# A change to a kernel

A Trainium2 kernel in Tile. Each change is traced through the code before it is run; then its result is given, and at the end why.

## The inputs

From the reference program:

~~~python
D_MODEL = 1024
BATCH = 1
SEQ = 1024
DEPTH = 2
DEC_BATCH = 1
DEC_SEQ = 32
PAST_LEN = 512
CHUNK = 64
N_A_LAYERS = DEPTH // 2
N_B_LAYERS = DEPTH - N_A_LAYERS
NH_A = 4
DK_A = 128
DV_A = 256
QK_A = NH_A * DK_A
V_A = NH_A * DV_A
CONV_W = 4
MLSTM_CHUNK = CHUNK
IN_A = 2 * QK_A + 2 * V_A + 2 * NH_A
NH_B = 16
NKV_B = 4
HD_B = 64
GQ_B = NH_B // NKV_B
KV_W = NKV_B * HD_B
N_PREV_CHUNKS = 8
BAND = N_PREV_CHUNKS * CHUNK
MAX_REL = 128
N_REL = 2 * MAX_REL + 1
D_FF = 4 * D_MODEL
ALPHA = (2 * DEPTH) ** 0.25
BETA = (8 * DEPTH) ** -0.25
LN_EPS = 1e-5
HEAD_NORM_EPS = 1e-6
kernel_name = 'yoco_mlstm_chunkband_stream_step'
~~~

The reference program's inputs, by name, type and shape:

~~~text
x_prompt: float32 [1, 1024, 1024]
x_sample: float32 [1, 32, 1024]
c_prompt: float32 [1, 1024]
c_sample: float32 [1, 1024]
state_conv: float32 [1, 1, 3, 1024]
state_C: float32 [1, 1, 4, 256, 128]
state_n: float32 [1, 1, 4, 128]
state_m: float32 [1, 1, 4]
cache_k: float32 [1, 512, 4, 64]
cache_v: float32 [1, 512, 4, 64]
w_ada: float32 [2, 1024, 6144]
b_ada: float32 [2, 6144]
ln_g: float32 [2, 2, 1024]
ln_b: float32 [2, 2, 1024]
w_in_a: float32 [1, 1024, 3080]
b_if_a: float32 [1, 8]
conv_w_a: float32 [1, 4, 1024]
conv_b_a: float32 [1, 1024]
mhn_g_a: float32 [1, 4, 256]
w_out_a: float32 [1, 1024, 1024]
w_ada_kv: float32 [1024, 2048]
b_ada_kv: float32 [2048]
w_kv: float32 [1024, 512]
w_q_b: float32 [1, 1024, 1024]
rel_bias_b: float32 [1, 16, 257]
w_out_b: float32 [1, 1024, 1024]
w_up: float32 [2, 1024, 4096]
w_down: float32 [2, 4096, 1024]
~~~

## The kernel

This version passes the check below. Parts that the changes do not touch are left out, as marked.

~~~python
from contextlib import ExitStack
import concourse.bass as bass
import concourse.tile as tile
from concourse import mybir
from concourse.masks import make_identity
from concourse._compat import with_exitstack
F32 = mybir.dt.float32
F32R = mybir.dt.float32r
AF = mybir.ActivationFunctionType
ALU = mybir.AluOpType
PSUM = bass.MemoryType.PSUM
DRAM = bass.MemoryType.DRAM
P = 128
D = 1024
KC = D // P
TP = 1024
# ... lines 17 to 28 left out
def segs(t0, n):
    out = []
    if t0 < TP:
        m = min(t0 + n, TP) - t0
        out.append((0, m, 0))
        if m < n:
            out.append((m, n - m, 1))
    else:
        out.append((0, n, 1))
    return out
class Flow:
    def __init__(self):
        self.tasks = []
    def add(self, gen, wait=0.0, now=False, carry=False):
        self.tasks.append([gen, next(gen) if now else wait, carry])
        return gen
    def tick(self, us=1.0):
        for t in list(self.tasks):
            t[1] -= us
            if t[1] <= 0:
                wait = next(t[0], self)
                if wait is self:
# ... lines 51 to 53 left out
    def finish(self, gen=None):
        for t in list(self.tasks):
            if gen is None or t[0] is gen:
                for _ in t[0]:
                    pass
                self.tasks.remove(t)
@with_exitstack
def trunk_kernel(ctx: ExitStack, tc: tile.TileContext, a, o):
# ... lines 62 to 64 left out
    dr = ctx.enter_context(tc.tile_pool(name="dram", bufs=1, space=DRAM))
    ring = ctx.enter_context(tc.tile_pool(name="ring", bufs=1, reuse_waits="tile"))
    def raw_tile(shape, name):
        return ring.tile(shape, F32, tag="raw", name=name, bufs=3)
# ... lines 69 to 71 left out
    def wtile(name, srcs, ncols=256, pool=None, eng=None, between=None):
        raw = raw_tile([P, 4, ncols], f"raw_{name}")
        for dst, src in srcs(raw):
            nc.sync.dma_start(dst, src)
        if pool is None:
            w = ring.tile([P, 2, 4, ncols], F32R, tag="wc", name=f"w_{name}", bufs=6)
# ... lines 78 to 86 left out
    def proj(ps, n, halves, j, mov):
        nk = 4 * len(halves)
        for k in range(nk):
# ... lines 90 to 94 left out
            nc.tensor.matmul(ps, wl, mov(0, k), start=False, stop=(k == nk - 1))
# ... lines 96 to 139 left out
    def nmt(name):
        return pa.tile([P, 512], F32, tag="nm", name=name, bufs=2)
    bank_n = [0]
    def bank(name):
        bank_n[0] += 1
        return (tpt, nmt, adat, mmt, tpt, nmt, mmt, mmt)[bank_n[0] % 8](name)
    def wc_tile(shape, name):
        return ring.tile(shape, F32, tag="wc", name=name, bufs=6)
# ... lines 148 to 251 left out
    def ada_fix(base, parts):
        for i, kind in parts:
# ... lines 254 to 259 left out
        for cnd in range(2):
# ... lines 261 to 284 left out
    def bias_table(tmp_f):
# ... lines 286 to 295 left out
        for h0 in range(0, 16, 4):
            yield 1.0
            nc.sync.dma_start(bias_d[h0:h0 + 4], bass.AP(e_d.tensor, e_d.offset + 640 * h0 + 63,
# ... lines 299 to 305 left out
        off = hl * UF + k * T + t0
        return U[:, off:off + n]
    def modulate(src, n, scale, shift, dst_h, dst_l, tmp, eng=None):
        nc.scalar.activation(dst_h, src, AF.Identity, bias=shift, scale=scale)
        if eng is None or eng is nc.gpsimd:
# ... lines 311 to 370 left out
    def neglogsig(dst, src):
        nc.scalar.activation(dst, src, AF.Abs)
        nc.scalar.activation(dst, dst, AF.Exp, scale=-1.0)
        nc.scalar.activation(dst, dst, AF.Ln, bias=1.0)
        nc.vector.scalar_tensor_tensor(dst, src, 0.0, dst, op0=ALU.min, op1=ALU.subtract)
# ... lines 376 to 383 left out
    def v_weight(h, half):
        def srcs(raw):
# ... lines 386 to 388 left out
            if h == 0:
                r.append((raw[:, :, 256:264], w_in[r0:r0 + 512, 3072:3080].rearrange("(k p) c -> p k c", p=P)))
# ... lines 391 to 408 left out
    def v_proj(h, after):
        ws = [v_weight(h, half) for half in range(2)]
        vts = []
        for t in range(NT):
# ... lines 413 to 415 left out
            vts.append(v_out(ps, h, t))
# ... lines 417 to 484 left out
    def qk_proj(h, after):
# ... lines 486 to 491 left out
        for j in range(2):
# ... lines 493 to 520 left out
            out.append(y)
# ... lines 522 to 537 left out
    def mlstm(h, qT, kT, vts):
# ... lines 539 to 545 left out
        live = {}
        def geo(c):
            return (CH, c * CH, c * CH) if c < NCK else (TS, TP + 3, TP)
        def scores(c):
            L, yo, to = geo(c)
            if c == NCK:
                cl = raw_tile([P, 2, P], f"cl_{h}")
                nc.sync.dma_start(cl, a["state_C"][0, 0, h].rearrange("(j p) k -> p j k", p=P))
                ps = tpt(f"clp_{h}")
                for j in range(2):
                    nc.tensor.transpose(ps[:, j * P:(j + 1) * P], cl[:, j], ident)
                c0 = A.tile([P, 258], F32, tag="ct", name=f"ct0_{h}", bufs=3)
                nc.vector.tensor_copy(c0[:, :256], ps[:, :256])
                nc.gpsimd.tensor_copy(c0[:, 256:257], n0c[:, h:h + 1])
                live["c0"] = c0
            W = A.tile([P, P], F32, tag="W", name=f"W_{h}_{c}", bufs=3)
            nc.scalar.activation(W[:L, :L], rc[:L, 0, to:to + L], AF.Exp, bias=ae[:L, c, h:h + 1])
            pst = tpt(f"S_{h}_{c}")
            nc.tensor.matmul(pst[:L, :L], kT[:, yo:yo + L], qT[:, yo:yo + L], start=True, stop=True)
            nc.tensor.transpose(pst[:L, 256:256 + P], kT[:, yo:yo + L], ident)
            sT = A.tile([P, P], F32, tag="sT", name=f"sT_{h}_{c}", bufs=2)
            nc.vector.tensor_mul(sT[:L, :L], pst[:L, :L], W[:L, :L])
            qc = None
            if c > 0:
                qc = A.tile([P, P], F32, tag="qc", name=f"qc_{h}_{c}", bufs=2)
                nc.gpsimd.tensor_mul(qc[:, :L], qT[:, yo:yo + L], rc[:, 1, to:to + L])
            kw = A.tile([P, P], F32, tag="kw", name=f"kw_{h}_{c}", bufs=2)
            nc.scalar.activation(kw[:L], pst[:L, 256:256 + P], AF.Copy, scale=W[:L, L - 1:L])
            live[c] = (sT, qc, kw)
        def values(c):
            L, yo, to = geo(c)
            sT, qc, kw = live[c]
            vt = vts[c]
            prev = live["c0"] if c == NCK else ct.get(c - 1)
            num = nmt(f"num_{h}_{c}")
            nc.tensor.matmul(num[:L, :257], sT[:L, :L], vt[:L, :257], start=True, stop=qc is None)
            if qc is not None:
                nc.tensor.matmul(num[:L, :257], qc[:, :L], prev[:, :257], start=False, stop=True)
            cu = nmt(f"cu_{h}_{c}")
            nc.tensor.matmul(cu[:, :257], kw[:L, :], vt[:L, :257], start=True, stop=True)
            cn = ct[c] = A.tile([P, 258], F32, tag="ct", name=f"ct_{h}_{c}", bufs=3)
            if prev is not None:
                nc.vector.scalar_tensor_tensor(cn[:, :257], prev[:, :257], albc[:, h, c:c + 1], cu[:, :257],
                                               op0=ALU.mult, op1=ALU.add)
            else:
                nc.vector.tensor_copy(cn[:, :257], cu[:, :257])
            slot = c % 3
            if slot == 0:
                live["sm"] = A.tile([P, 3, 8], F32, tag="sm", name=f"sm_{h}_{c}", bufs=2)
                if c + 3 > NCK:
                    nc.gpsimd.memset(live["sm"], 1.0)
            sm = live["sm"]
            st = A.tile([P, 6], F32, tag="st", name=f"st_{h}_{c}", bufs=3)
            nc.vector.bn_stats(st[:L], num[:L, :256])
            nc.vector.bn_aggr(sm[:L, slot, 0:2], st[:L])
            hn = live[c] = A.tile([P, 256], F32, tag="hn", name=f"hn_{h}_{c}", bufs=4)
            nc.scalar.copy(hn[:L], num[:L, :256])
            nc.scalar.copy(sm[:L, slot, 2:3], num[:L, 256:257])
            if slot == 2:
                scales(c - 2, sm)
# ... lines 606 to 642 left out
        for i in range(NT + 3):
            if i < NT:
                scores(i)
            if 1 <= i <= NT:
                values(i - 1)
# ... lines 648 to 667 left out
    for _ in xT[0]:
        pass
    for k in range(6, 8):
        ada_mm(k)
    vw.append(v_weight(0, 1))
# ... lines 673 to 675 left out
    for _ in uT[0]:
        pass
    flow.add(small_params(), SP)
    def next_u(bi, k):
        if bi < 2:
            if bi or k > 1:
                next(xT[bi + 1])
                next(uT[bi + 1])
            if k == KC - 1:
                for g in (xT[bi + 1], uT[bi + 1]):
                    for _ in g:
                        pass
# ... lines 688 to 694 left out
        room = ring.tile([P, 2112], F32, tag="wc", name="ada_room", bufs=6)
# ... lines 696 to 708 left out
    for h in range(1, NH):
# ... lines 710 to 716 left out
        qk.append(qk_proj(h, after_qk))
        vts.append(v_proj(h, tick))
# ... lines 719 to 737 left out
    units = [0]
# ... lines 739 to 743 left out
    def after_o():
        flow.tick()
        units[0] += 1
        if units[0] % 4 == 0:
            flow.add(split_heads(*TBS[units[0] // 4 - 1]))
# ... lines 749 to 755 left out
    class Halves:
        def __init__(self, tiles, t0=0, n=T):
# ... lines 758 to 760 left out
        def __getitem__(self, at):
            if at[1] == slice(None):
                return self.part(at[2].start, at[2].stop - at[2].start)
            k, t = at[1], at[2] if len(at) > 2 else slice(0, self.n)
            k0 = k.start if isinstance(k, slice) else k
            i = k0 // 4
            k = slice(k0 - 4 * i, k.stop - 4 * i) if isinstance(k, slice) else k - 4 * i
# ... lines 768 to 784 left out
    def make_layer(acc, pp, uo, cut=None):
        def mm(name):
            return pp(name)
        def modulate_cut(x, t0, n, gb, k, nm):
            tmp = tmp_t([P, 384], f"ut_{nm}")
            tiles = []
            off = 0
            while off < n:
                w = min(n - off, cut - (t0 + off) % cut)
                tiles.append((off, w))
# ... lines 795 to 805 left out
        def norm(ti, ni, nm, w, affine=True, after=None):
            t0, n = TBS[ti]
            x = acc[ti]
            def t2(name):
                return tmp_t([P, 2, n], f"{name}_{nm}")
            def halves(s, name):
                sr = tmp_t([P, 2, n], f"{name}r_{nm}", F32R)
                split(sr[:, 0], sr[:, 1], s[:, 0])
                return sr
            def total(sr, name):
                ps = mm(f"{name}_{nm}")
# ... lines 817 to 848 left out
            for i in range(0, KC, 2):
                nc.vector.tensor_mul(x[:, i:i + 2], x[:, i:i + 2], w2[:, 0:1].broadcast_to([P, 2, n]))
                for k in (i, i + 1):
                    if cut:
                        modulate_cut(x[:, k], t0, n, comb[:, ni, k], k, f"{nm}_{k}")
                        continue
                    for off, m, cnd in segs(t0, n):
                        tmp = tmp_t([P, 384], f"ut_{nm}_{k}_{off}")
# ... lines 857 to 871 left out
        def pieces(t0, n):
# ... lines 873 to 875 left out
            for ti, (b0, bn) in enumerate(TBS):
                lo, hi = max(t0, b0), min(t0 + n, b0 + bn)
                if hi > lo:
                    out.append((lo - t0, hi - lo, acc[ti][:, :, lo - b0:hi - b0]))
# ... lines 880 to 921 left out
        def add_gated(ti, ps, gate, fc):
            for off, m, cnd in segs(*TBS[ti]):
                x = acc[ti][:, fc, off:off + m]
                nc.vector.scalar_tensor_tensor(x, ps[:, off:off + m], gate[:, fc, cnd:cnd + 1], x,
                                               op0=ALU.mult, op1=ALU.add)
        def add_gated_at(t0, n, ps, gate, fc):
            for off, m, x in pieces(t0, n):
                for o, mm_, cnd in segs(t0 + off, m):
                    xs = x[:, fc, o:o + mm_]
                    nc.vector.scalar_tensor_tensor(xs, ps[:, off + o:off + o + mm_], gate[:, fc, cnd:cnd + 1], xs,
                                                   op0=ALU.mult, op1=ALU.add)
        def out_proj(groups, order, wsrc, mov, gate, after_tb, nm, width=None, after_pr=None):
            for gi, grp in enumerate(groups):
                ws = {pr: [wsrc(pr, half) for half in range(2)] for pr in grp}
                for ti in order:
                    n = TBS[ti][1]
                    nn = n if width is None else width[ti]
                    for pr in grp:
                        for j in range(2):
                            ps = mm(f"op_{nm}_{2 * pr + j}_{ti}")
# ... lines 942 to 946 left out
                    if gi == len(groups) - 1:
                        after_tb(ti)
        return mm, norm, norm_out, out_proj, gain_shift, add_gated_at
    QN = T // 4
# ... lines 951 to 974 left out
    def mlp7(L):
# ... lines 976 to 978 left out
        hd = [[dr.tile([7, P, kg, 2, QN], F32, name=f"hd{l}_{g}_{tp}") for tp in range(2)]
# ... lines 980 to 997 left out
        def h_place(pb, tp):
            g = [i for i, (p0, kg) in enumerate(GRP) if p0 <= pb][-1]
            return hd[g][tp][:, :, pb - GRP[g][0]].rearrange("f p l t -> p f (l t)")
        def h_forms(pb, tp, H):
# ... lines 1002 to 1009 left out
            dst = h_place(pb, tp)
            nc.vector.tensor_sub(H[:, 4:6], H[:, 0:3:2], bass.AP(H.tensor, H[:, 1].offset, [H.ap[0], [-QN, 2], [1, QN]]))
            split(hl[:, :, 0], hl[:, :, 1], H[:, 1:5])
            nc.sync.dma_start(dst[:, 0:4], hl.bitcast(F32).rearrange("p f l t -> p f (l t)"))
# ... lines 1014 to 1017 left out
            nc.sync.dma_start(dst[:, 4:7], hm.bitcast(F32).rearrange("p f l t -> p f (l t)"))
# ... lines 1019 to 1069 left out
        def forms(src, kg, nm):
            raw = []
            for i in range(2):
                r = raw_tile([P, kg, 256], f"rdn_{nm}_{i}")
                nc.sync.dma_start(r, src(i))
                raw.append(r)
            out = []
            def pair():
                w = ring.tile([P, 2, 2, kg, P], F32R, tag="wc", name=f"wf_{nm}_{len(out)}", bufs=6)
# ... lines 1079 to 1087 left out
            s1, s2, s3, s4 = (tmp_t([P, kg, P], f"s{i}_{nm}") for i in range(4))
# ... lines 1089 to 1133 left out
        units = [(g, m, [(tp0,), (tp1,)] if g + m == 0 else [(tp0, tp1)]) for g in range(len(grps)) for m in range(4)]
        def dn_forms(i):
            g, m, _ = units[i]
            p0, kg = GRP[g]
            return forms(lambda s_: w_dn[p0 * 256:(p0 + kg) * 256, m * 256:(m + 1) * 256].rearrange(
                "(k s p) c -> s p k c", s=2, p=P)[s_], kg, f"d{l}_{i}")
        seq = L.seq
        jobs = [(n, tp) for n, (pb, tps) in enumerate(seq) for tp in tps]
        makers = [lambda pb=pb: up_forms(pb) for pb, _ in seq] + [lambda i=i: dn_forms(i) for i in range(len(units))]
        preps, got = {}, {}
        def prep(n):
            if n < len(makers):
                preps[n] = makers[n]()
                next(preps[n])
        def advance(n, i):
            if n + 1 in preps and i in (0, 1, 3, 5):
                got[n + 1] = next(preps[n + 1])
# ... lines 1151 to 1160 left out
        def h_load(g, c, hl=None):
            src = hpl[4 * order_p[g] + c]
            if hl is not None:
# ... lines 1164 to 1169 left out
        def dn_plain(g, fc, t0, n):
            ps = mm(f"dn{l}_{g}_{fc}_{t0}")
            proj(ps[:, :n], n, [w_plain(g, fc // 2)], fc % 2, lambda hl, k: hs_p[g, k](hl, t0, n))
            L.add(t0, n, ps, L.gate, fc)
# ... lines 1174 to 1185 left out
        next(tf)
        next(tf)
        rest = L.first[3:]
        for j, pb in enumerate(rest):
            for f in range(2):
# ... lines 1191 to 1197 left out
                    exts[tp1] = ring.tile([P, 2, KG, QN], F32R, tag="wc", name=f"exu_{l}", bufs=6)
# ... lines 1199 to 1202 left out
                for n in {2: (1,), 3: (1,), 4: (1,), 5: (1,), 6: (1,), 7: (1,), 8: (0,), 9: (0,), 11: (0, 2),
                          12: (2,), 13: (2, 0)}.get(at, ()):
                    if n < 2:
                        next(tfs[n], None)
                    else:
                        got[0] = next(preps[0])
# ... lines 1209 to 1214 left out
        def fill(g, into, most=99):
            kg = GRP[g][1]
            while want and len(rooms.free) >= kg and most:
                most -= 1
                if g >= len(GRP) - 3:
                    late = g == len(GRP) - 1 or g == len(GRP) - 2 and len(into) < 10
                    rooms.free.sort(key=lambda r: any(r[0] is t for t in f4s[:3]) == late)
                tp, f = want.pop(0)
                into[tp, f] = rooms.load(hd[g][tp][f], kg)
        def unit(g, m, phases, ws, step, after):
            kg = GRP[g][1]
            for tps in phases:
                ps = {}
                for i, (w, f, b, c, q) in enumerate(PRODS):
# ... lines 1229 to 1241 left out
                    if tps is phases[-1]:
                        step(i)
        prep(1)
        got[0] = next(preps[0])
# ... lines 1246 to 1280 left out
        if not NW:
            assert not first_h
            L.down()
            for g in range(8):
                if g < 7:
                    for pr in range(4):
# ... lines 1287 to 1294 left out
                        for fc in (2 * pr, 2 * pr + 1):
                            for t0, n in TBS if g else blocks_p:
                                dn_plain(g, fc, t0, n)
                else:
                    for pr in range(4):
                        w_plain(g, pr)
                    for t0, n in L.blocks:
                        for fc in range(KC):
                            dn_plain(g, fc, t0, n)
# ... lines 1304 to 1311 left out
        with tc.manual_schedule(engines={mybir.EngineType.PE}):
            for i, (g, m, phases) in enumerate(units):
# ... lines 1314 to 1317 left out
                    rooms.add(ring.tile([P, KG, 2, QN], F32R, tag="wc", name=f"fx_w{l}", bufs=6))
# ... lines 1319 to 1340 left out
        for t0, n in L.blocks:
            for fc in range(KC):
                ps = mm(f"dn{l}_{fc}_{t0}")
                proj(ps[:, :n], n, [ws[fc // 2]], fc % 2, lambda hl, k: hs[k][:, hl, t0:t0 + n])
                L.add(t0, n, ps, L.gate, fc)
# ... lines 1346 to 1359 left out
    mm, norm, _, out_proj, _, add_gated_at = make_layer(acc, bank, uap)
# ... lines 1361 to 1379 left out
    h_cm.__exit__(None, None, None)
    def ada_some():
        yield from ada_cols(a["w_ada_kv"], 0, 96, 8, mm, tmp_t, ADA_B)
    def ada_rest():
        yield from ada_wide(a["w_ada"][1], 0, 48, 24, mm, tmp_t, wc_tile, ADA_W)
        yield from bias_table(tmp_t)
        yield from ada_wide(a["w_ada"][1], 3 * D, 72, 24, mm, tmp_t, wc_tile, ADA_W)
        yield from ada_wide(a["w_ada_kv"], D, 104, 8, mm, tmp_t, wc_tile, ADA_W)
        ada_fix(48, [(1, "sc"), (2, "g"), (4, "sc"), (5, "g")])
        ada_fix(96, [(1, "sc")])
        combine(1, lng(1), lnb(1), ada_part(1, 1), ada_part(1, 0))
        combine(2, lng(2), lnb(2), ada_part(1, 4), ada_part(1, 3))
    class L0:
        wups = wup0
        l, nw, pace, alloc, add, gate = 0, 0, 480, mm, add_gated_at, ada_part(0, 5)
        blocks = TBS
        pairs, quarters = (0, 1), (0, 1, 2, 3)
        first = FIRST
        seq = [(pb, (1,) if pb in FIRST else (0, 1)) for pb in SEQ]
        def u(hl, k, q):
            return uap(hl, k, q * QN, QN)
        def ready(i):
            flow.finish(norms[fwd[i]])
        def rows(k, n, hl):
            return U[:, hl * UF + k * T:hl * UF + (k + n) * T].rearrange("p (k t) -> p k t", t=T)
        def u4(hl, tp, kap, q):
            t0 = (2 * tp + q) * QN
            return L0.rows(4 * kap, 4, hl)[:, :, t0:t0 + QN]
        def strips(i):
            tp = L0.pairs[0]
            return L0.rows(2 * i % KC, 2, 2 * i // KC)[:, :, 2 * tp * QN:2 * (tp + 1) * QN]
        def half(c):
            return L0.rows(2 * c, 2, 0)
        def scratch(i):
            t = accp0.tile([P, 2, 2, KG, QN], F32R, tag=f"acc{i}", name=f"TF0_{i}")
            return [[t[:, n, hl] for hl in range(2)] for n in range(2)]
        def reload(m):
            i = m // 2
            if m % 2 == 0:
                acc["all"].tiles[i] = acc_half0(i, "ACX")
            k = m % 2 * 2
            nc.sync.dma_start(acc["all"].tiles[i][:, k:k + 2], xsp[3][:, 4 * i + k:4 * i + k + 2])
        def seven():
            norms["ada"] = flow.add(ada_some())
        def down():
            flow.finish(norms["ada"])
            norms["ada"] = flow.add(ada_rest(), carry=True)
        def after(blk):
            t0, n = blk
            ti = TBS.index(blk)
            flow.finish(norms["ada"])
            norms[ti] = flow.add(norm(ti, 1, f"n01_{ti}", W01[ti], False, lambda ti: acc_dma(
                xsp[1][:, :, t0:t0 + n], acc[ti], True)), now=NOW)
    mlp7(L0)
    qo_cm, QOT = [], []
    def qo(c):
        return QOT[c // 6][:, :, :, c % 6, :]
    wq = a["w_q_b"][0]
    for gi, grp in enumerate(((0, 1, 2), (3,))):
        ws = {pr: [wblock(f"q{pr}_{half}", wq, 512 * half, 256 * pr) for half in range(2)] for pr in grp}
        for ti, (t0, n) in enumerate(TBS):
            if gi == 0:
                flow.finish(norms[ti])
                if ti == 1:
                    flow.finish(norms[2])
                    acc_cm0.__exit__(None, None, None)
                qo_cm.append(tc.tile_pool(name=f"qo{ti}", bufs=1, reuse_waits="tile"))
                QOT.append(qo_cm[ti].__enter__().tile([P, 2, 2, 6 if ti < 2 else 5, 256], F32R, name=f"QO{ti}"))
                if ti == 2:
                    nc.vector.memset(qo(16)[:, :, :, 128:256].bitcast(F32), 0.0)
            for fc in [f for pr in grp for f in (2 * pr, 2 * pr + 1)]:
                g, r = fc // 2, 2 * (fc % 2)
                gp, e = g // 2, g % 2
                ps = mm(f"q_{fc}_{t0}")
                proj(ps[:, :n], n, ws[fc // 2], fc % 2, lambda hl, k: uap(hl, k, t0, n))
                for hd in range(2):
                    for off, m, cnd in segs(t0, n):
                        if cnd == 0:
                            dst = QOT[ti][:, e, gp, 0:m // 64, (r + hd) * 64:(r + hd + 1) * 64]
                            src = ps[64 * hd:64 * hd + 64, off:off + m].rearrange("p (c i) -> p c i", i=64)
# ... lines 1460 to 1466 stand in the diff
    up_cm.__exit__(None, None, None)
    NKEY = TP + 512 + TS
    kv_cm = tc.tile_pool(name="kv", bufs=1, side="right", reuse_waits="tile")
    kvp = kv_cm.__enter__()
    kk = [kvp.tile([P, 4, NKEY], F32R, name=f"k{i}") for i in range(2)]
    V = kvp.tile([P, 13, 256], F32, name="V")
    wkv = [[wblock(f"kv{pr}_{half}", a["w_kv"], 512 * half, 256 * pr) for half in range(2)] for pr in range(2)]
    KCOPY = [(nc.scalar.copy, nc.scalar.copy), (nc.vector.tensor_copy, nc.vector.tensor_copy)]
    def put_keys(src, m, pos, nm, wait=0.0):
        kd = [tmp_t([P, 256], f"kd{i}_{nm}", F32R) for i in range(2)]
        nc.scalar.copy(kd[0][:m], src)
        nc.vector.tensor_sub(kd[1][:m], src, kd[0][:m].bitcast(F32))
        yield wait
        ps = bank(f"kt_{nm}").rearrange("p (i b t) -> p i b t", i=2, b=2)
        for i in range(2):
            for b in range(2):
                nc.tensor.transpose(ps[:, i, b, :m], kd[i][:m, b * P:(b + 1) * P].bitcast(F32), ident[:m, :m])
        for i in range(2):
            for g0 in range(2):
                for half in range(2):
                    dst = kk[i][64 * half:64 * half + 64, g0::2, pos:pos + m]
                    KCOPY[i][half != g0](dst, ps[64 * g0:64 * g0 + 64, i, :, :m])
    ck, cv = a["cache_k"][0].rearrange("s g d -> s (g d)"), a["cache_v"][0].rearrange("s g d -> s (g d)")
    kvss = cp.tile([P, 2, KC, 2], F32, name="kvss")
    kvsc, kvsh = kvss[:, 0], kvss[:, 1]
    for cnd in range(2):
        nc.vector.tensor_mul(kvsc[:, :, cnd], lng(1), ada[:, 104:112, cnd])
        nc.vector.tensor_mul(kvsh[:, :, cnd], lnb(1), ada[:, 104:112, cnd])
        nc.vector.tensor_add(kvsh[:, :, cnd], kvsh[:, :, cnd], ada[:, 96:104, cnd])
    def kv_input(t):
        m = P if t < NT - 1 else TS
        cnd = 0 if t < NT - 1 else 1
        xr = raw_tile([P, KC, P], f"x1_{t}")
        nc.sync.dma_start(xr[:, :, :m], xsp[1][:, :, t * P:t * P + m])
        uk = ring.tile([P, 2, KC, P], F32R, tag="wc", name=f"uk_{t}", bufs=6)
        if m < P:
            nc.vector.memset(uk.bitcast(F32), 0.0)
        x = xr[:, :, :m]
        nc.gpsimd.tensor_mul(x, x, kvsc[:, :, cnd:cnd + 1].broadcast_to([P, KC, m]))
        nc.vector.tensor_add(x, x, kvsh[:, :, cnd:cnd + 1].broadcast_to([P, KC, m]))
        split(uk[:, 0, :, :m], uk[:, 1, :, :m], x)
        return uk
    uks = [kv_input(0), kv_input(1)]
    def cached_keys(t):
        cr = tmp_t([P, 256], f"ck_{t}")
        nc.sync.dma_start(cr, ck[t * P:(t + 1) * P])
        nc.sync.dma_start(V[:, 8 + t], cv[t * P:(t + 1) * P])
        yield 3.0
        yield from put_keys(cr, P, TP + t * P, f"c{t}", 2.0)
    at_cm = tc.tile_pool(name="attn", bufs=1, reuse_waits="tile")
    at = at_cm.__enter__()
    bias, sbias = [], []
    def bias_load(i):
        nb, ns = ((3, 0), (3, 0), (2, 1), (0, 3))[i]
        bt = ring.tile([P, 2112], F32, tag="wc", name=f"bias{i}", bufs=6)
        b3 = bt[:, :nb * 576].rearrange("p (b j) -> p b j", j=576) if nb else None
        for hd in range(2 if nb else 0):
            h0 = 2 * len(bias) + hd
            nc.sync.dma_start(b3[64 * hd:64 * hd + 64], bias_d[h0:h0 + 2 * nb - 1:2].rearrange("h i j -> i h j"))
        s3 = bt[:, nb * 576:nb * 576 + ns * 544].rearrange("p (b j) -> p b j", j=544) if ns else None
        for r in range(4 if ns else 0):
            h0 = 4 * len(sbias) + r
            nc.sync.dma_start(s3[32 * r:32 * r + 32],
                              bias_d[h0:h0 + 4 * ns - 3:4, :32, :544].rearrange("h i j -> i h j"))
        bias.extend(b3[:, j] for j in range(nb))
# ... lines 1532 to 1543 stand in the diff
            at.tile([P, 640], F32, tag="p", name=f"p_{nm}", bufs=4)
        if off:
            nc.gpsimd.memset(p[:, :off], 0.0)
        z = p[:, off:off + nk]
        w = parts[0][2]
        np_ = len(parts)
        nc.vector.tensor_tensor_reduce(out=z.rearrange("p (b w) -> p b w", b=np_), in0=s[:, :np_, :w],
                                       in1=bt.rearrange("p (b w) -> p b w", b=np_), op0=ALU.add, op1=ALU.min,
                                       scale=-0.125, scalar=3e38, accum_out=mx[:, 0:1])
        nc.scalar.activation(z, z, AF.Exp, bias=mx[:, 0:1], scale=-1.0, accum_out=mx[:, 1:2])
        return p, z
    def normalize(units, mx):
        n = len(units)
        nc.vector.reciprocal(mx[:, 2, :n], mx[:, 1, :n])
        for i, (_, z) in enumerate(units):
            nc.gpsimd.tensor_scalar(z, z, mx[:, 2, i:i + 1], 1.0, op0=ALU.mult, op1=ALU.mult)
    def transposed(ps_, wid, e, nm):
        nt = (wid + P - 1) // P
        nq = len(ps_) * P
        pt_sb = ring.tile([P, 5, 256], F32, tag="wc", name=f"pT_{nm}_{e}", bufs=6)
        for j0 in range(0, nt, 2):
            pt = psT.tile([P, 2, 256], F32, tag="pt", name=f"pt_{nm}_{e}_{j0}", bufs=3)
            js = range(j0, min(nt, j0 + 2))
            for j in js:
                kp = min(P, wid - j * P)
                for pr in range(len(ps_)):
                    nc.tensor.transpose(pt[:kp, j - j0, pr * P:(pr + 1) * P], ps_[pr][:, j * P:j * P + kp], ident)
            if wid >= (js[-1] + 1) * P:
                jss = [(j0, len(js), P)]
            else:
                jss = [(j, 1, min(P, wid - j * P)) for j in js]
            for j, m, kp in jss:
                dst, src = pt_sb[:kp, j:j + m, :nq], pt[:kp, j - j0:j - j0 + m, :nq]
                ncopy[0] += 1
                if ncopy[0] % 2:
                    nc.scalar.copy(dst, src)
                else:
                    nc.vector.tensor_copy(dst, src)
            yield pt_sb
    ncopy = [0]
    def weighted_values(gp, pts, nq, wid, vt0, dst, nm):
        nt = (wid + P - 1) // P
        pv = psT.tile([P, 256], F32, tag="pv", name=f"pv_{nm}", bufs=1)
        for j in range(nt):
            kp = min(P, wid - j * P)
            for e in range(2):
                g = 2 * gp + e
                nc.tensor.matmul(pv[64 * e:64 * e + 64, :nq], V[:kp, vt0 + j, g * 64:(g + 1) * 64], pts[e][:kp, j, :nq],
                                 start=(j == 0), stop=(j == nt - 1))
        hi, lo, src = dst(0), dst(1), pv[:, :nq]
        if nq < 256:
            src = src.rearrange("p (r i) -> p r i", i=TS)
        nc.scalar.copy(hi, src)
        nc.vector.tensor_sub(lo, src, hi.bitcast(F32))
    class Group:
        def __init__(self, gp, c, e):
# ... lines 1600 to 1606 stand in the diff
                self.off = self.k0 % P
# ... lines 1608 to 1620 stand in the diff
        def values(self):
            if self.c < 16:
                dst = lambda hl: qo(self.c)[:, hl, self.gp, :]
            else:
                dst = lambda hl: qo(16)[:, hl, self.gp, :].rearrange("p (r i) -> p r i", i=64)[:, :, :TS]
            weighted_values(self.gp, [pts[self.gp, self.c, i] for i in range(2)], self.n * P, self.wid, self.vt0, dst,
                            self.nm)
    pts = {}
    wo = a["w_out_b"][0]
    wo_pre = {}
    def wo_block(pr, half):
        cols = wo[:, 256 * pr:256 * pr + 256]
        return wtile(f"ob{pr}_{half}", lambda raw: [
            (raw[64 * e:64 * e + 64], cols[(2 * half + e) * 256:(2 * half + e + 1) * 256].rearrange(
                "(r d) c -> d r c", d=64)) for e in range(2)])
    wide, slim = (8, 12, 13, 14, 15, 9, 10, 11), ((7, 6, 5, 4, 16, 3, 2, 1, 0), (16, 7, 6, 5, 4, 3, 2, 1, 0))
    todo = []
    for gp in range(2):
        for i in range(17):
            c = slim[gp][i // 2] if i % 2 else wide[i // 2] if i < 16 else slim[gp][8]
            if not gp and i < 2:
                c = 7 + i
            todo += [(gp, c, e, gp and e and i in (8, 11)) for e in range(2)]
    def near_bias(e):
        b = raw_tile([P, 2, 512], f"near_{e}")
        for hd in range(2):
            nc.sync.dma_start(b[64 * hd:64 * hd + 64],
                              bias_d[4 * e + hd:4 * e + hd + 3:2, :, 64:576].rearrange("h i j -> i h j"))
# ... lines 1649 to 1654 stand in the diff
            normalize(groups[0].units, groups[0].mx)
    for t in range(NT):
        if t in (0, 1, 3, 4):
            flow.add(cached_keys((0, 1, 3, 4).index(t)))
        if t >= NT - 2:
            early(t - NT + 2)
        m = P if t < NT - 1 else TS
        uk = uks[t]
        pk = [bank(f"kv{i}_{t}")[:, :256] for i in range(2)]
        for i in range(2):
            for k in range(KC):
                w = wkv[i][k // 4]
                nc.tensor.matmul(pk[i], uk[:, 0, k], w[:, 0, k % 4], start=(k == 0), stop=False)
                nc.tensor.matmul(pk[i], uk[:, 0, k], w[:, 1, k % 4], start=False, stop=False)
                nc.tensor.matmul(pk[i], uk[:, 1, k], w[:, 0, k % 4], start=False, stop=(k == KC - 1))
            if i == 0:
                flow.tick()
        vi = t if t < NT - 1 else 12
        nc.scalar.copy(V[:m, vi], pk[1][:m])
        flow.add(put_keys(pk[0][:m], m, t * P if t < NT - 1 else TP + 512, f"n{t}"))
        flow.tick()
        if t >= 4:
            ks = tmp_t([P, 256], f"ks_{t}")
            nc.scalar.copy(ks[:m], pk[0][:m])
            dk, dv = (o["k_p"], o["v_p"]) if t < NT - 1 else (o["k_s"], o["v_s"])
            r0 = (t - 4) * P if t < NT - 1 else 0
            nc.sync.dma_start(dk[0, r0:r0 + m].rearrange("s g d -> s (g d)"), ks[:m])
            nc.sync.dma_start(dv[0, r0:r0 + m].rearrange("s g d -> s (g d)"), V[:m, vi])
        if t + 2 < NT:
            uks.append(kv_input(t + 2))
        if t == NT - 3:
            near.update({e: near_bias(e) for e in range(2)})
        if t >= NT - 3:
            bias_load(t - NT + 3)
    flow.finish()
    near.clear()
    nun[0] = 4
    ps0.__exit__(None, None, None)
    bias_load(3)
    psT_cm = tc.tile_pool(name="psT", bufs=1, space=PSUM, reuse_waits="tile")
    psT = psT_cm.__enter__()
    with tc.manual_schedule(engines={mybir.EngineType.PE}):
        act_order = tc.manual_schedule(engines={mybir.EngineType.PE, mybir.EngineType.Activation})
        act_order.__enter__()
        for n in range(2, len(todo) + 4):
            if n == 6:
# ... lines 1701 to 1719 stand in the diff
                wo_pre[0, len(wo_pre)] = wo_block(0, len(wo_pre))
    psT_cm.__exit__(None, None, None)
    at_cm.__exit__(None, None, None)
    kv_cm.__exit__(None, None, None)
    def more_wo(ti):
        if ti:
            for half in range(2):
                wo_pre[3 - ti, half] = wo_block(3 - ti, half)
    acc_cm1 = tc.tile_pool(name="acc1", bufs=1, side="right", reuse_waits="tile")
    accp = acc_cm1.__enter__()
    def acc_half(i, name):
        return accp.tile([P, 4, T], F32, tag=f"acc{i}", name=f"{name}{i}")
    acc = open_acc(acc_half)
    for ti in rev:
        t0, n = TBS[ti]
        acc_dma(xsp[1][:, :, t0:t0 + n], acc[ti])
        more_wo(ti)
    u2_cm, u2p, u2 = [], {}, {}
    def open_u2(pr):
        u2_cm.append(tc.tile_pool(name=f"u2p{pr}", bufs=1, side="right", reuse_waits="tile"))
        u2p[pr] = u2_cm[-1].__enter__()
        u2[pr] = u2p[pr].tile([P, 2, KC, 2 * QN], F32R, tag="u2", name=f"u2_{pr}")
    def u2ap(hl, k, t0, n):
        pr, t = divmod(t0, 2 * QN)
        return u2[pr][:, hl, k, t:t + n]
    open_u2(1)
    psD_cm = tc.tile_pool(name="psD", bufs=1, space=PSUM, reuse_waits="tile")
    psD = psD_cm.__enter__()
    mm, norm, norm_out, out_proj, gain_shift, add_gated_at = make_layer(
        acc, lambda name: psD.tile([P, 512], F32, tag="mm", name=name, bufs=8), u2ap, 2 * QN)
    def wo_get(pr, half):
        return wo_pre.pop((pr, half), None) or wo_block(pr, half)
    def o_mov(hl, k, ti):
        return QOT[ti][:, hl, k // 4, :, (k % 4) * 64:(k % 4 + 1) * 64]
    def end_out1(ti):
        t0, n = TBS[ti]
        norms[ti] = flow.add(norm(ti, 2, f"n10_{ti}", W10[ti], True, lambda ti: acc_dma(
            xsp[2][:, :, t0:t0 + n], acc[ti], True)), now=NOW)
        qo_cm[ti].__exit__(None, None, None)
        if ti == 1:
            open_u2(0)
    for ti in rev:
        for k in range(KC):
            gain_shift(ti, 1, k)
    wup1 = {}
    def early_up(ti, pr):
        if ti == rev[-1] and pr:
            wup1[FIRST[pr - 1]] = up_weights(1, FIRST[pr - 1])
    out_proj([(0,), (1, 2, 3)], rev, wo_get, o_mov, ada_part(1, 2), end_out1, "b", width=[384, 384, 320],
             after_pr=early_up)
    class L1:
        wups = wup1
        l, nw, pace, alloc, add, gate = 1, 14, 64, mm, add_gated_at, ada_part(1, 5)
        blocks = [(0, 288), (288, 256), (544, 256), (800, 256)]
        pairs, quarters = (1, 0), (3, 2, 1, 0)
        first = FIRST
        seq = [(pb, (0,) if pb in FIRST else (1, 0)) for pb in SEQ]
        def u(hl, k, q):
            return u2[q // 2][:, hl, k, q % 2 * QN:(q % 2 + 1) * QN]
        def ready(i):
            flow.finish(norms[rev[i]])
        def u4(hl, tp, kap, q):
            return u2[tp][:, hl, 4 * kap:4 * kap + 4, q * QN:(q + 1) * QN]
        def scratch(i):
            t = accp.tile([P, 2, 2, KG, QN], F32R, tag=f"acc{i}", name=f"TF{i}")
            return [[t[:, n, hl] for hl in range(2)] for n in range(2)]
        def reload(m):
            i = m // 2
            if m % 2 == 0:
                acc["all"].tiles[i] = acc_half(i, "ACX")
            k = m % 2 * 2
            nc.sync.dma_start(acc["all"].tiles[i][:, k:k + 2], xsp[2][:, 4 * i + k:4 * i + k + 2])
        def rooms(pr):
            t = u2p[pr].tile([P, 4, KG, 2, QN], F32R, tag="u2", name=f"fx_{pr}")
            return [t[:, i] for i in range(4)]
        def seven():
            pass
        def end(f4p):
            yb = u2p[0].tile([P, 8, D], F32, tag="u2", name="yb")
            L1.ybuf = [yb[:, i] for i in range(8)]
# ... lines 1800 to 1803 left out
        def put_out(t, m, yr, hf):
            for off, n, cnd in segs(t, m):
                dst = o["y_sample"][0, t + off - TP:t + off - TP + n] if cnd else o["y_prompt"][0, t:t + n]
                nc.sync.dma_start(dst[:, 512 * hf:512 * hf + 512], yr[off:off + n, 512 * hf:512 * hf + 512])
# ... lines 1808 to 1847 left out
~~~

## The check

Each version is built for the chip and then run in the instruction-level simulator with its race detector on. The run must end, and the outputs must be finite and agree with the reference within bounds. A version can fail by a data race, a semaphore race, a deadlock, NaN or inf, wrong values, a read of memory that it has not written, or a refusal by the build. The simulator fills memory that was never written with NaN and refuses most reads of bytes that still belong to an earlier tile. Tile gives a tile its slot at its first write; tiles of one tag take their slots in the order in which the code first writes them, while other ready work may be reordered; a deadlock over slots is found when the kernel is built.

## Change 1, to the kernel above

~~~diff
--- before.py
+++ after.py
@@ -1460,7 +1460,8 @@
                         else:
                             dst = qo(16)[:, e, gp, (r + hd) * 32:(r + hd + 1) * 32]
                             src = ps[64 * hd:64 * hd + 64, off:off + m]
-                        hi, lo = dst[64 * hd:64 * hd + 64], dst[64 - 64 * hd:128 - 64 * hd]
+                        h0 = 0 if cnd else 64 * (fc % 2)
+                        hi, lo = dst[h0:h0 + 64], dst[64 - h0:128 - h0]
                         nc.scalar.copy(hi, src)
                         nc.vector.tensor_sub(lo, src, hi.bitcast(F32))
                 flow.tick(n / 96)
@@ -1532,12 +1533,12 @@
         sbias.extend(s3[:, j] for j in range(ns))
     nun, near, groups = [7], {}, {}
     bank_n[0] += 6
-    def softmax_unit(qst, g, k0, nk, bt, off, mx, nm):
-        s = bank(f"s_{nm}")[:, None] if near else psT.tile([P, 2, 512], F32, tag="s", name=f"s_{nm}", bufs=2)
-        parts = [(0, 0, nk)] if nk <= 512 else [(0, 0, nk // 2), (1, nk // 2, nk // 2)]
-        for b, j0, w in parts:
-            for i in range(2):
-                nc.tensor.matmul(s[:, b, :w], qst, kk[i][:, g, k0 + j0:k0 + j0 + w], start=(i == 0), stop=(i == 1))
+    def key_parts(nk):
+        return [(0, 0, nk)] if nk <= 512 else [(0, 0, nk // 2), (1, nk // 2, nk // 2)]
+    def score_tile(nm):
+        return bank(f"s_{nm}")[:, None] if near else psT.tile([P, 2, 512], F32, tag="s", name=f"s_{nm}", bufs=2)
+    def softmax_unit(s, nk, bt, off, mx, nm):
+        parts = key_parts(nk)
         nun[0] += 1
         i = nun[0] % 12
         p = tmp_t([P, 640], f"p_{nm}") if i < 5 else raw_tile([P, 640], f"p_{nm}") if i < 8 else \
@@ -1600,7 +1601,7 @@
             self.gp, self.c, self.e, self.g = gp, c, e, 2 * gp + e
             self.nm = f"{gp}_{c}"
             self.mx = at.tile([P, 3, 2], F32, tag="mx", name=f"mx_{self.nm}_{e}", bufs=6)
-            self.units = []
+            self.units, self.ss = [], []
             self.n = 2 if c < 16 else 1
             if c < 16:
                 self.nk, self.k0 = min(c + 1, 9) * 64, max(0, c - 8) * 64
@@ -1608,13 +1609,34 @@
                 self.wid, self.vt0 = self.off + self.nk, (self.k0 - self.off) // P
             else:
                 self.nk, self.k0, self.off, self.wid, self.vt0 = 544, TP, 0, 544, 8
+        def key_products(self, pr, i, rows=slice(0, P)):
+            if pr == len(self.ss):
+                self.ss.append(score_tile(f"{self.nm}_{self.e}{pr}"))
+            for b, j0, w in key_parts(self.nk):
+                nc.tensor.matmul(self.ss[pr][:, b, :w], qo(self.c)[rows, self.e, self.gp, pr * P:(pr + 1) * P],
+                                 kk[i][rows, self.g, self.k0 + j0:self.k0 + j0 + w], start=(i == 0), stop=(i == 1))
+        def high(self):
+            self.key_products(0, 0)
+        def low(self):
+            if self.n == 1 or near:
+                for pr in range(self.n):
+                    if pr:
+                        self.key_products(pr, 0)
+                    self.key_products(pr, 1)
+                return
+            self.key_products(1, 0)
+            for b, j0, w in key_parts(self.nk):
+                for pr in range(2):
+                    r = slice(64 * pr, 64 * pr + 64)
+                    nc.tensor.matmul(self.ss[pr][:, b, :w], qo(self.c)[r, self.e, self.gp, pr * P:(pr + 1) * P],
+                                     kk[1][r, self.g, self.k0 + j0:self.k0 + j0 + w], start=False, stop=True)
         def scores(self, pr):
             if pr >= self.n:
                 return
             bt = near[self.e][:, pr] if near else \
                 bias[2 * self.g + pr][:, 576 - self.nk:] if self.c < 16 else sbias[self.g]
-            self.units.append(softmax_unit(qo(self.c)[:, self.e, self.gp, pr * P:(pr + 1) * P], self.g, self.k0, self.nk,
-                                           bt, self.off, self.mx[:, :, pr], f"{self.nm}_{self.e}{pr}"))
+            self.units.append(softmax_unit(self.ss[pr], self.nk, bt, self.off, self.mx[:, :, pr],
+                                           f"{self.nm}_{self.e}{pr}"))
         def turn(self):
             for pts[self.gp, self.c, self.e] in transposed([p for p, _ in self.units], self.wid, self.e, self.nm):
                 yield
@@ -1649,6 +1671,8 @@
         return b
     def early(n):
         groups[n] = Group(*todo[n][:3])
+        groups[n].high()
+        groups[n].low()
         for pr in range(2):
             groups[n].scores(pr)
         if n:
@@ -1701,19 +1725,27 @@
                 act_order.__exit__(None, None, None)
             new, done = n if n < len(todo) else None, groups.pop(n - 4, None)
             old = groups.get(n - 2 if n < 4 else n - 3) if n != 4 else None
-            if new is not None:
+            if n == 4:
                 groups[n] = Group(*todo[n][:3])
-                groups[n].scores(0)
-            if n == 4:
+                groups[n].high()
                 groups[1].values()
             if done and done.e and n > 5:
                 done.values()
             if groups.get(n - 1):
                 normalize(groups[n - 1].units, groups[n - 1].mx)
             turn = old.turn() if old else iter(())
-            next(turn, None)
+            if n % 2 == 0 and n > 5:
+                next(turn, None)
             if new is not None:
-                groups[n].scores(1)
+                if n != 4:
+                    groups[n] = Group(*todo[n][:3])
+                    groups[n].high()
+                if n % 2 == 0 or n < 6:
+                    for _ in turn:
+                        pass
+                groups[n].low()
+                for pr in range(2):
+                    groups[n].scores(pr)
             for _ in turn:
                 pass
             if new is not None and todo[n][3]:
~~~

### Trace

1. Hunks in order.
 - Hunk 1: q high/low halves in QO move to rows chosen by `h0 = 0 if cnd else 64 * (fc % 2)` instead of `64 * hd`.
 - Hunk 2: `softmax_unit` loses its matmuls and takes `s`; `key_parts` and `score_tile` (bank tiles, or PSUM tag "s", bufs 2) are split out.
 - Hunk 3: Group gains `ss`, `key_products`, `high`, `low`; `low` has K=64 matmuls on rows 0:64 and 64:128; `scores` passes `self.ss[pr]`.
 - Hunk 4: `early` calls `high` and `low`.
 - Hunk 5: the PE order of high, turn, low, scores and values in the main loop.

2. Hunk 1, layout. For the prompt, r = 2*(fc%2) and the columns are (r+hd)*64. fc=0 fills columns 0:128 with hi in rows 0:64 and lo in 64:128. fc=1 fills columns 128:256 with hi in rows 64:128 and lo in 0:64. So column block pr has hi at rows 64*pr for both heads. For the sample, h0=0 and all four 32-column heads have hi at rows 0:64. `128 - h0` gives 0:64 for h0=64, so each block of 128 rows is written in full. Nothing is left unwritten and the two heads use disjoint columns.

3. Hunk 1, operand legality. With fc=0, hd=1, `nc.scalar.copy(hi, src)` reads PSUM at partition 64 and writes SBUF at 0. The existing `KCOPY[i][half != g0](dst, ps[64 * g0:...])` makes the same shift on ScalarE. `nc.vector.tensor_sub(lo, src, hi.bitcast(F32))` now has src in PSUM at 64 and hi in SBUF at 0. The Trainium skill's VectorE page restricts start partitions between SBUF inputs; here there is one SBUF input and one PSUM input, also within the limit of one PSUM input. It is neither the refused form nor the hanging form, since is_A needs two SBUF tensor inputs.

4. Hunk 3, arithmetic. put_keys writes key group g into both halves of kk[i]: `for half in range(2): dst = kk[i][64 * half:...]`. The full product with kk[0] gives (qhi+qlo)·khi for any placement of hi. `low` adds rows `slice(64 * pr, 64 * pr + 64)` of q against kk[1], which by step 2 is qhi·klo. Only qlo·klo is dropped, a product of two rounding remainders; the key and value projection in this same kernel keeps three of four products. Could the sample pick the wrong rows? It has n=1, so `self.n == 1 or near` takes the full 128 rows: all four products. The values are sound.

5. PSUM flags. A 576-key group has parts (0,0,288) and (1,288,288); s[:, b] is 512 fp32, one bank each. key_products(pr, 0) starts each bank with start=True across 128 output partitions, before any start=False there. key_products(1, 0) opens ss[1] in other banks and does not clear ss[0]'s bits. The near groups have c=7, nk=512, one part, so `bank(...)[:, None]` with b=0 is enough; index 1 is never touched. For pr=1 near, `len(self.ss)` is 1, a new tile is made, then i=0 and i=1 follow. Each ss entry exists before `scores` uses it.

6. Do the row tiles collide? In `low`, rows 0:64 write ss[0] and rows 64:128 write ss[1]. These are live tiles of tag "s", each two whole banks, so the row-tile pair never shares a bank. That is the arrangement the PSUM page's rule on row tiles asks for.
 What of full-row then row-tile in one bank? For nk=64 the sequence is full into ss[1], row tile 0 into ss[0], row tile 64 into ss[1]. The full matmul occupies rows 64:128 too, so the later one is not on independent rows; the TensorE page says matmuls start and end in program order. This is the narrowest point. A detector judging only by the tile's start row could object, but no printed line shows such a rule.
 After a sample group the slots swap parity, so row tile 0 may meet a bank last used by row tile 64; a VectorE read and slot release lie between.

7. Operands: qo and kk are both F32R and both start at the same partition (0 or 64) with K=64; the output has 128 columns from partition 0. Start rows 0 and 64 are legal tile positions.

8. Main loop, first trips.
 - n=2: old=0. normalize(1), high(2), turn(0) drained, low(2), scores(2).
 - n=3: turn(1) likewise.
 - n=4: high(4), values of pair 0/1, normalize(3), empty turn, low, scores. `if n != 4` prevents a second Group.
 - n=5: turn(2), drained because n<6.
 - n=6: one step of turn(3), high(6), the rest of turn(3), low, scores.
 - n=7: values of pair 2/3, high, low, scores, then turn(4) in the final loop.
 Each turn(m) follows normalize(m): normalize(0) is in early(1), the others at m+1.

9. Slot order, with PE fixed in code order. high(n) needs the s slot that scores(n-1) read; that VectorE read is earlier in code. low(n) opens ss[1], likewise freed. Both s slots are held only inside one group. PSUM is s 2×2 banks, pt 3, pv 1, in all 8, unchanged. pt's copies precede its next reuse in code.
 Could p run out when scores(n) now comes before turn(n-3) on odd n? Twelve p places serve two units per group, so a place returns six groups later. With the counter reset to 4, n=3's second unit takes the place of group 0's first, read by turn(0) at n=2; n=4's units take places read at n=2 and n=3; n=8 takes those of group 2, read at n=5. No wait points forward.

10. pT tiles (tag wc). With four bias tiles held, two slots remain. turn(0) and turn(1) fill them; values at n=4 precede turn(2) at n=5; values at n=7 precede turn(4). The wo_block calls stay after the turn at the same n; their raw tiles wait for earlier p tiles as far as printed, and the next raw p at n=56 comes after turn(50) at n=53. No new cycle appears. ACT order until n=6 also follows code order, with dependences all backward.

11. Overwrite of q: `values` writes qo(c)[:, hl, gp], the q of e=0 and e=1. Pair (n-5, n-4) had both `low` calls by iteration n-4; at n=4, qo(7) was consumed in `early`. The tracker sees these accesses in the right order.

12. Last trips: n=68 has new None; old=65, an even trip takes one step and the final loop drains it. turn(67) comes at n=70, and at n=71 `done` is 67, whose values run. Nothing is skipped. In `early`, keys 0..511 come from put_keys at the same ticks as before; two consecutive bank tiles are now held together, and the bufs of some bank tags are in lines left out.

13. Weighing: layout, sums, flags and slots all close. The riskiest new access is the row-64 K=64 matmul accumulating into ss[1] just after a full-row one; it closes by `self.ss[pr]`, which keeps different half-row tiles in separate banks, and by TensorE's program order. The mixed-start tensor_sub is second. The forecast is a pass.

Verdict before the run: it passes the check (chance of passing: 77 in 100).

### Result

The version passed the check. It also gave the right result on a Trainium2 chip.

## Why change 1 passed

A near version deadlocked:

~~~text
DeadlockException: Deadlock detected!
Tile pT_0_12_0_15736 (needed by I-15742, InstTensorCopy from kernel.py::1580) is waiting for a slot of tag 'wc' of pool 'ring' (bufs=6); all of that tag's slots are held by bias0_15350, bias1_15438, bias2_15529, bias3_15550, pT_0_8_0_15666, pT_0_8_1_15703.
Tile pt_0_12_1_0_15778 (needed by I-15779, InstMatmult from kernel.py::1571) is waiting for a slot of tag 'pt' of pool 'psT' (bufs=3); all of that tag's slots are held by pt_0_12_0_0_15737, pt_0_12_0_2_15760, pt_0_12_0_4_15766.
If the tiles on a line above must be live at the same time, raise bufs= for their tag or give some of them another tag.
[cut]
~~~

From that version to this one:

~~~diff
--- before.py
+++ after.py
@@ -1587,6 +1587,4 @@
         pv = psT.tile([P, 256], F32, tag="pv", name=f"pv_{nm}", bufs=1)
         for j in range(nt):
-            if j and j == (nt + 1) // 2:
-                yield
             kp = min(P, wid - j * P)
             for e in range(2):
@@ -1648,5 +1646,5 @@
             else:
                 dst = lambda hl: qo(16)[:, hl, self.gp, :].rearrange("p (r i) -> p r i", i=64)[:, :, :TS]
-            return weighted_values(self.gp, [pts[self.gp, self.c, i] for i in range(2)], self.n * P, self.wid, self.vt0, dst,
+            weighted_values(self.gp, [pts[self.gp, self.c, i] for i in range(2)], self.n * P, self.wid, self.vt0, dst,
                             self.nm)
     pts = {}
@@ -1723,27 +1721,30 @@
         act_order = tc.manual_schedule(engines={mybir.EngineType.PE, mybir.EngineType.Activation})
         act_order.__enter__()
-        vals = iter(())
-        for n in range(2, len(todo) + 5):
+        for n in range(2, len(todo) + 4):
             if n == 6:
                 act_order.__exit__(None, None, None)
             new, done = n if n < len(todo) else None, groups.pop(n - 4, None)
             old = groups.get(n - 2 if n < 4 else n - 3) if n != 4 else None
-            if new is not None:
+            if n == 4:
                 groups[n] = Group(*todo[n][:3])
                 groups[n].high()
-            if n == 4:
-                for _ in groups[1].values():
-                    pass
+                groups[1].values()
             if done and done.e and n > 5:
-                vals = done.values()
+                done.values()
             if groups.get(n - 1):
                 normalize(groups[n - 1].units, groups[n - 1].mx)
             turn = old.turn() if old else iter(())
-            next(turn, None)
+            if n % 2 == 0 and n > 5:
+                next(turn, None)
             if new is not None:
+                if n != 4:
+                    groups[n] = Group(*todo[n][:3])
+                    groups[n].high()
+                if n % 2 == 0 or n < 6:
+                    for _ in turn:
+                        pass
                 groups[n].low()
                 for pr in range(2):
                     groups[n].scores(pr)
-            next(vals, None)
             for _ in turn:
                 pass
~~~

The easiest break was the `wc` tag: six slots, four held by `bias0` to `bias3`, so only two pT tiles can live. The first copy of a new pT waits until values of the older pair have read its two tiles.

The near version split `values` with a `yield`. At n=7 only the first half of pair 2/3 (c=8) was issued, after `next(turn, None)` for group 4. At n=8 the PE order put the first transposes of group 5 (`pt_0_12_1_0`) before the second `next(vals, None)`. Those transposes needed a `pt` slot. All three (j0 = 0, 2, 4 of a 576-wide unit) held group 4's output, whose copies waited for `pT_0_12_0`. That waited for `pT_0_8_0` and `pT_0_8_1`, released only by the values half behind the blocked transposes. The printed part of the message names these holders; tying them to the half is from the code.

Here `done.values()` issues the whole pair at n=7 before any step of `turn(4)`, so the fixed PE order never places a release behind its waiter. Rule: in a `manual_schedule` that orders PE, a slot's last reader on PE must precede PE work that depends on that slot; it comes from the code and message.

The trace in hindsight. Step 10 decided it: two free `wc` slots, and "values at n=7 precede turn(4)".

Step 10 is also false in "the next raw p at n=56". After four one-unit sample groups, group n's first unit has count 2n-3; n=52 gives 101, index 5, so raw p tiles come at n=52 (two) and n=53 (one), with none at n=56. The `wo_block` raw tile of n=51 and the two p tiles of n=52 replace those of groups 46 and 47, turned at n=49 and 50; the one of n=53 replaces the `wo_block` tile, whose reads are in left-out lines. The conclusion survives, as the build shows.

Step 6's "row tile 0 may meet a bank last used by row tile 64" does not follow from parity: sample groups come in pairs, one tile each, and parity returns.

Step 12's bank bufs and the tmp slots rest on left-out lines. The pass and chip run settle the mixed-start subtraction and row-tile doubts for this kernel.

To carry over. When a manually ordered PE loop is regrouped, list for each full tag the instruction that releases a slot and check that it is issued before the transposes whose copies need that slot, including work deferred by a generator's `yield`.
